# Decoder layer with attention, a gated mixer branch and routed experts

A Trainium2 kernel in Tile, and a series of changes to it. Each change is traced through the code, then its result is given.

Phase A computes modulation vectors, normalised activations, attention and a second mixer branch, then mixes them through `gate`, `proj` and the `w_out` loop into `xs`. Most weights arrive by DMA from SP, whose order is fixed by `tc.manual_schedule`, into `u8` tiles, and many are split into high and low `F32R` parts for three-matmul products. After `phase_a.close()`, the pools `mo`, `big2` and `b2` serve the experts: `h2_tiles` writes `gh`, `gl` and `h2r`, while `router` ranks the experts by token count. The generators `dense` and `stack` then stream expert weights in two interleaved streams, with `prep` gathering each stack's tokens, and `accumulate` adds the results into `xs`. Tile derives the semaphores, gives a tile its slot at its first write, and frees the slot after its last reader.

## The inputs

The reference program's inputs, by name, type and shape:

~~~text
x: float32 [1, 256, 2048]
c: float32 [1, 2048]
positions: int32 [1, 256]
w_ada: float32 [1, 2048, 12288]
b_ada: float32 [1, 12288]
norm_mix_g: float32 [1, 2048]
w_in: float32 [1, 2048, 9040]
q_a_norm_g: float32 [1, 512]
w_uq: float32 [1, 512, 1536]
kv_a_norm_g: float32 [1, 256]
w_ukv: float32 [1, 256, 2048]
q_norm_g: float32 [1, 192]
k_norm_g: float32 [1, 192]
conv_w: float32 [1, 4, 2048]
conv_b: float32 [1, 2048]
b_mlstm_gates: float32 [1, 2, 8]
mlstm_norm_g: float32 [1, 1024]
w_proj_a: float32 [1, 1024, 2048]
w_proj_b: float32 [1, 1024, 2048]
w_out: float32 [1, 2048, 2048]
norm_ffn_g: float32 [1, 2048]
w_group: float32 [1, 2048, 4]
b_group: float32 [1, 4]
w_router: float32 [1, 2048, 32]
b_router: float32 [1, 32]
w_gate_e: float32 [1, 32, 2048, 512]
w_up_e: float32 [1, 32, 2048, 512]
w_down_e: float32 [1, 32, 512, 2048]
~~~

## The kernel

This version passes the check below. Parts that the changes do not touch are left out, as marked.

~~~python
from contextlib import ExitStack
import numpy as np
import concourse.bass as bass
import concourse.tile as tile
from concourse import mybir
from concourse._compat import with_exitstack
F32 = mybir.dt.float32
F32R = mybir.dt.float32r
I32 = mybir.dt.int32
U32 = mybir.dt.uint32
AF = mybir.ActivationFunctionType
ALU = mybir.AluOpType
AX = mybir.AxisListType
PSUM = bass.MemoryType.PSUM
P = 128
T = 256
D = 2048
KT = D // P
H = 8
EPS = 1e-6
NE = 32
NEG = -1.0e30
HEAD_QK = 4
A2_BUFS = 40
TURN = [4, 9]
B2 = 12
AHEAD = 6
ADA_NUM, ADA_DEN = 3, 7
GATE_AHEAD = 4
HEAD_N = 7 + HEAD_QK
def _slots(*spec):
    out, n = {}, 0
    for name, w in spec:
        out[name] = slice(n, n + w)
        n += w
    return out, n
COLS, NCOLS = _slots(("b_ada", 96), ("mix_g", 16), ("qa_g", 4), ("kva_g", 2), ("qn_g", 1), ("qr_g", 1), ("kn_g", 1),
                     ("kr_g", 1), ("conv_w", 64), ("conv_b", 16), ("ml_g", 8), ("ffn_g", 16), ("gate_b", 16),
                     ("route_b", 36), ("inv", 1), ("cond", 16))
CONST, NCONST = _slots(("ident", 128), ("ones", 128), ("ustrict", 128), ("iota1", 128), ("giota", 32), ("eiota", 32),
                       ("ltmask", 32), ("static", 32), ("ecol", 1), ("scol", 1))
MASKS, NMASKS = _slots(("causal", 128), ("mask_st", 384), ("upper", 256), ("rot", 128), ("dup", 128), ("sel8", 64))
DENSE = 0
HEAVY = [("dense", 0), ("dense", 1), ("dense", 2), ("stack", 3, 1), ("stack", 4, 1), ("stack", 5, 1), ("stack", 6, 1)]
LIGHT = [("stack", 15, 4), ("stack", 19, 4), ("stack", 23, 4), ("stack", 27, 4), ("stack", 7, 2), ("stack", 9, 2),
         ("stack", 11, 2), ("stack", 13, 2)]
@with_exitstack
def decoder_layer_kernel(ctx, tc, xT, c, pos, cols_d, const_d, mask_d, w_ada, w_head, w_half, w_blk, w_mlv, w_pa, w_pb, w_out,
                         w_uq, w_ukv, w_rt, w_gu, w_dn, outT, probe=lambda *a: None):
    nc = tc.nc
    act, vec, pe, pool = nc.scalar, nc.vector, nc.tensor, nc.gpsimd
    ctx.enter_context(tc.manual_schedule(engines={mybir.EngineType.SP}))
    keep = ctx.enter_context(tc.tile_pool(name="keep", bufs=1))
    psum = ctx.enter_context(tc.tile_pool(name="psum", bufs=8, space=PSUM))
    big = ctx.enter_context(tc.tile_pool(name="big", bufs=9))
    w4 = ctx.enter_context(tc.tile_pool(name="w4", bufs=3))
    def bank(name):
        return psum.tile([P, 512], F32, name=name, tag="bank")
    def u8(name, dt=F32):
        return big.tile([P, 2048], dt, name=name, tag="u8")
    def flat(x):
        return x.rearrange("p a t -> p (a t)")
    def by2(x):
        return x.rearrange("p (a t) -> p a t", t=T)
    xs = keep.tile([P, KT, T], F32, name="xs")
    cols = keep.tile([P, NCOLS], F32, name="cols")
    const = keep.tile([P, NCONST], F32, name="const")
    mod = keep.tile([P, 96], F32, name="mod")
    gs = keep.tile([P, 2, KT], F32, name="gs")
    bada1 = keep.tile([P, 96], F32, name="bada1")
    epsc = keep.tile([P, 1], F32, name="epsc")
    rstd2 = keep.tile([P, T], F32, name="rstd2")
    lsb = keep.tile([36, T], F32, name="lsb")
    lcol = keep.tile([36, 1], F32, name="lcol")
    lg = keep.tile([P, 2, 40], F32, name="lg")
    def col(name, i=0, n=1, p0=0, p1=P):
        s = COLS[name].start + i
        return cols[p0:p1, s:s + n]
    def con(name, a=0, b=None, p1=P):
        s = CONST[name]
        return const[:p1, s.start + a:(s.stop if b is None else s.start + b)]
    ident, ones = con("ident"), con("ones")
    cond = u8("cond")
    nc.sync.dma_start(cond, c.to_broadcast([P, D]))
    nc.scalar.dma_start(cols, cols_d)
    nc.scalar.dma_start(const, const_d)
    act.activation(cond, cond, AF.Silu)
    for i in range(2):
        nc.sync.dma_start(xs[:, 8 * i:8 * i + 8], xT[:, 8 * i:8 * i + 8])
    vec.memset(epsc, EPS)
    pool.memset(lg, NEG)
    vec.tensor_scalar(bada1, col("b_ada", 0, 96), 1.0, None, op0=ALU.add)
    def ada(i):
        raw = u8("raw")
        nc.sync.dma_start(raw, w_ada[i])
        vec.scalar_tensor_tensor(raw, raw, 1.0, cond, op0=ALU.mult, op1=ALU.mult, accum_out=mod[:, i:i + 1])
    def ada_bias(a, b):
        vec.tensor_tensor(mod[:, a:b], mod[:, a:b], col("b_ada", a, b - a), op=ALU.add)
    def ada_gain(which, k0, k1, base, g):
        s = slice(base + k0, base + k1)
        if k1 - k0 == 1:
            vec.tensor_scalar(gs[:, which, k0:k1], mod[:, s], bada1[:, s], col(g, k0), op0=ALU.add, op1=ALU.mult)
        else:
            vec.tensor_tensor(gs[:, which, k0:k1], mod[:, s], bada1[:, s], op=ALU.add)
            vec.tensor_tensor(gs[:, which, k0:k1], gs[:, which, k0:k1], col(g, k0, k1 - k0), op=ALU.mult)
    def rsqrt(out, ssum, n):
        act.activation(out, ssum, AF.Ln, bias=epsc, scale=1.0 / n)
        act.activation(out, out, AF.Exp, scale=-0.5)
    phase_a = ExitStack()
    a1 = phase_a.enter_context(tc.tile_pool(name="a1", bufs=1))
    a2 = phase_a.enter_context(tc.tile_pool(name="a2", bufs=A2_BUFS))
    masks = a1.tile([P, NMASKS], F32, name="masks")
    nc.scalar.dma_start(masks, mask_d)
    def msk(name, a=0, b=None, p1=P):
        s = MASKS[name]
        return masks[:p1, s.start + a:(s.stop if b is None else s.start + b)]
    def t2(name, dt=F32):
        return a2.tile([P, 512], dt, name=name, tag="t2")
    def pair(name, dt=F32):
        return by2(t2(name, dt))
    def split(raw):
        n = raw.shape[-1]
        hi = w4.tile([P, 1024], F32R, name="whi", tag="whi")[:, :n]
        lo = w4.tile([P, 1024], F32R, name="wlo", tag="wlo")[:, :n]
        act.activation(hi, raw, AF.Copy)
        vec.tensor_tensor(lo, raw, hi.bitcast(F32), op=ALU.subtract)
        return hi, lo
    def split_act(src, name):
        hi, lo = pair(name + "h", F32R), pair(name + "l", F32R)
        act.activation(hi, src, AF.Copy)
        vec.tensor_tensor(lo, src, hi.bitcast(F32), op=ALU.subtract)
        return hi, lo
    def mm3(out, wh, wl, xh, xl, first, last):
        pe.matmul(out, wh, xh, start=first, stop=False)
        pe.matmul(out, wh, xl, start=False, stop=False)
        pe.matmul(out, wl, xh, start=False, stop=last)
    ssum = bank("ssum")
    acc = t2("acc")
# ... lines 139 to 146 left out
    rsqrt(rstd[:, :T], ssum[:, :T], D)
    hh = [u8("hh", F32R).rearrange("p (k t) -> p k t", t=T) for _ in range(2)]
    hl = [u8("hl", F32R).rearrange("p (k t) -> p k t", t=T) for _ in range(2)]
    def hhk(k):
        return hh[k // 8][:, k % 8]
    def hlk(k):
        return hl[k // 8][:, k % 8]
# ... lines 154 to 158 left out
    def step():
        while side:
            try:
                next(side[0])
                return
            except StopIteration:
                side.pop(0)
    def tick():
        ticks[0] += 1
        step()
        if headless[0] and rest_ada and (ticks[0] * ADA_NUM) // ADA_DEN > ((ticks[0] - 1) * ADA_NUM) // ADA_DEN:
            i = rest_ada.pop(0)
            ada(i)
            ada_done.get(i, lambda: None)()
    def emit():
        w, fn, after = pend.pop(0)
        fn(*w)
        if after:
            after()
        tick()
    def push(raw, fn, after=None):
        pend.append((split(raw), fn, after))
        if len(pend) > 1:
            emit()
    def flush():
        while pend:
            emit()
    def load(src):
        raw = u8("raw")
        nc.sync.dma_start(raw, src)
        return raw
    def push_block(raw, out, kt, xh, xl, after=None):
        for h in range(kt // 8):
            def fn(wh, wl, h=h):
                for k in range(8):
                    n = h * 8 + k
                    s = slice(k * P, (k + 1) * P)
                    mm3(out, wh[:, s], wl[:, s], xh(n), xl(n), n == 0, n == kt - 1)
            push(raw[:, h * 1024:(h + 1) * 1024], fn, after if h == kt // 8 - 1 else None)
    def evac(src, name, gain=None):
        t = t2(name)
        if gain:
            act.activation(t, src, AF.Identity, scale=col(gain))
        else:
            act.activation(t, src, AF.Copy)
        return by2(t)
    def square(src):
        t = t2("sq")
        act.activation(t, src, AF.Square)
        return by2(t)
    hb = [bank("hb") for _ in range((HEAD_N + 1) // 2)]
    hblk = [hb[i // 2][:, (i % 2) * T:(i % 2 + 1) * T] for i in range(HEAD_N)]
    part = {}
    def half_pair(src, half, after):
        raw = load(src[half])
        b = bank("hp")
        for i in range(2):
            push_block(raw[:, i * 1024:(i + 1) * 1024], b[:, i * T:(i + 1) * T], 8, lambda k: hhk(k + 8 * half),
                       lambda k: hlk(k + 8 * half), (lambda: after(b)) if i else None)
# ... lines 218 to 234 left out
    def keep_part(*keys):
        def after(bs):
            for key, b in zip(keys, bs if isinstance(bs, list) else [bs]):
                part[key] = t2("part")
                act.activation(part[key], b, AF.Copy)
        return after
    def add_part(*keys, then=None):
        def after(bs):
            for key, b in zip(keys, bs if isinstance(bs, list) else [bs]):
                vec.tensor_tensor(part[key], b, part[key], op=ALU.add)
            if then:
                then()
        return after
    def first_halves():
        for i in range(6):
            half_pair(w_half[i], 0, keep_part(("qk", i)))
            yield
        for nh in range(2):
            yield from v_half(nh, 0, keep_part(("v", nh, 0), ("v", nh, 1)))
        for i in range(4):
            half_pair(w_half[6 + i], 0, keep_part(("o", i)))
            yield
    trig = t2("trig")
    cs, sn = trig[:, :T], trig[:, T:]
    def rope_tables():
        pi = a2.tile([P, T], I32, name="pi", tag="t2")
# ... lines 261 to 275 left out
    cq, sqc, ckv, nar, qk = [], [], [], [], [None] * 8
    def conv(i, src):
        if qk[i // 2] is None:
            qk[i // 2] = pair("qk")
        t = qk[i // 2]
        y = t[:, i % 2]
        act.activation(y, src, AF.Identity, bias=col("conv_b", i), scale=col("conv_w", 48 + i))
        for s in (1, 2, 3):
            vec.scalar_tensor_tensor(y[:, s:], src[:, :T - s], col("conv_w", 16 * (3 - s) + i), y[:, s:],
                                     op0=ALU.mult, op1=ALU.add)
        if i % 2:
            act.activation(t, t, AF.Silu)
# ... lines 288 to 298 left out
    def after_head():
        headless[0] = True
        side.extend([head_out(), lora_norm(), k_rope()])
    rope_tables()
    def conv_pair(i):
        for j in range(2):
            conv(HEAD_QK + 2 * i + j, part["qk", i][:, j * T:(j + 1) * T])
            yield
# ... lines 307 to 325 left out
    vv, kro = [], []
    def rope(src, n):
        w = n * T
        rp = bank("rp")
        pe.matmul(rp[:, :w], msk("rot"), flat(src)[:, :w], start=True, stop=True)
        a, b = pair("ra"), pair("rb")
        for dst, s0, tr in ((a, src, cs), (b, by2(rp), sn)):
            vec.tensor_tensor(dst[:, :n], s0[:, :n], tr[:, None, :].to_broadcast([P, n, T]), op=ALU.mult)
        vec.tensor_tensor(a[:, :n], a[:, :n], b[:, :n], op=ALU.add)
        return a
    stat = {}
    SC = 192.0 ** -0.5
    def sel(h):
        return con("ident", h, h + 1, p1=8).to_broadcast([8, P])
# ... lines 340 to 352 left out
    def q_rope(i):
        yield
        qr[i] = rope(qr[i], 2)
        yield
    def q_gemm():
        for ch in (2, 0, 1):
            raw = load(w_uq[ch])
            for half in range(2):
                b = bank("qb")
                def fn(wh, wl, b=b):
                    for j in range(2):
                        for k in range(4):
                            s = slice(j * 512 + k * P, j * 512 + (k + 1) * P)
                            xh, xl = cn[k // 2]
                            mm3(b[:, j * T:(j + 1) * T], wh[:, s], wl[:, s], xh[:, k % 2], xl[:, k % 2], k == 0, k == 3)
                def after(b=b, ch=ch, half=half):
                    s = square(b)
                    if ch == 2:
                        qr[half], sqr[half] = evac(b, "qr", "qr_g"), s
                        side.append(q_rope(half))
                    else:
                        pr = 2 * ch + half
                        qn[pr] = evac(b, "qn", "qn_g")
                        side.append(head_stat("q", pr, s, sqr[pr // 2][:, pr % 2]))
# ... lines 377 to 388 left out
    rq = a1.tile([P, 2, 8], F32, name="rq")
    def qk_scale():
        rows = []
        for which in "qk":
            r = a2.tile([8, T], F32, name="rrow", tag="t2")
# ... lines 394 to 417 left out
            def fn(wh, wl, bs=bs):
                for i in range(4):
                    for k in range(2):
                        s = slice(i * 256 + k * P, i * 256 + (k + 1) * P)
                        mm3(bs[i // 2][:, (i % 2) * T:(i % 2 + 1) * T], wh[:, s], wl[:, s], xh[:, k], xl[:, k], k == 0, k == 1)
            def after(bs=bs, half=half):
                for i in range(2):
                    s = square(bs[i])
                    kn[2 * half + i] = evac(bs[i], "kn", "kn_g")
                    side.append(head_stat("k", 2 * half + i, s, kro[1]))
# ... lines 428 to 431 left out
            def fn(wh, wl, vb=vb):
                for k in range(2):
                    ns = slice(k * 512, k * 512 + 512)
                    for tt in range(2):
                        ts = slice(tt * P, (tt + 1) * P)
                        pe.matmul(vb[tt], xh[:, k, ts], wh[:, ns], start=k == 0, stop=False)
                        pe.matmul(vb[tt], xl[:, k, ts], wh[:, ns], start=False, stop=False)
                        pe.matmul(vb[tt], xh[:, k, ts], wl[:, ns], start=False, stop=k == 1)
            def after(vb=vb):
                row = []
                for tt in range(2):
                    v = t2("vv")
                    act.activation(v, vb[tt], AF.Copy)
                    row.append(v)
                vv.append(row)
            push(raw[:, nh * 1024:(nh + 1) * 1024], fn, after)
    def vslice(v, st, h):
        return v[h // 4][st][:, (h % 4) * P:(h % 4 + 1) * P]
    oT = [None] * 4
    def score(out, h, ts, ns):
        pr = h // 2
        pe.matmul(out, qn[pr][:, h % 2, ts], kn[pr][:, h % 2, ns], start=True, stop=False)
        pe.matmul(out, qr[pr // 2][:, pr % 2, ts], kr[pr][:, h % 2, ns], start=False, stop=True)
    def softmax(s, h0, nh, w, tt):
        sv = s.rearrange("p (h w) -> p h w", w=w)
        mx = a1.tile([P, 8], F32, name="mx", bufs=4)
# ... lines 458 to 508 left out
    def ml_v():
        for nh in range(2):
            def then(nh=nh):
                mlv[nh] = [part["v", nh, 0], part["v", nh, 1]]
            for _ in v_half(nh, 1, add_part(("v", nh, 0), ("v", nh, 1), then=then)):
                pass
    ml = {}
    def ml_gates():
        li = a1.tile([P, 2, 8], F32, name="li")
        lf = a1.tile([P, 6, 16], F32, name="lf")
# ... lines 519 to 555 left out
        acol = a1.tile([P, 2, 8], F32, name="acol")
        vec.tensor_tensor(acol, cb[:, 0:16].rearrange("p (a h) -> p a h", h=8), li, op=ALU.add)
        sc = [a2.tile([8, 384], F32, name=f"sc{i}", tag="t2") for i in range(2)]
# ... lines 559 to 565 left out
        m = a2.tile([8, 384], F32, name="mrow", tag="t2")
        vec.tensor_copy(m[:, 0:T], sc[i][:, P:])
        vec.tensor_copy(m[:, T:], sc[i][:, T:384])
        em = a2.tile([8, T], F32, name="em", tag="t2")
# ... lines 570 to 578 left out
    def ml_heads():
# ... lines 580 to 606 left out
        dn = a2.tile([8, T], F32, name="dn", tag="t2")
# ... lines 608 to 631 left out
    def pick(lst, i):
        return lambda k: lst[k // 2][i][:, k % 2]
    def pair_gemm(srcs, name, after):
        b = bank(name)
        for i in range(2):
            push_block(load(srcs[i]), b[:, i * T:(i + 1) * T], KT, hhk, hlk, (lambda: after(b)) if i else None)
    def proj_gemm(src, x, after):
        raw = load(src)
        b = bank("pjb")
        for i in range(2):
            push_block(raw[:, i * 1024:(i + 1) * 1024], b[:, i * T:(i + 1) * T], 8, pick(x, 0), pick(x, 1),
                       (lambda: after(b)) if i else None)
    firsts, n_first = first_halves(), 0
    for k in range(KT):
        ada(16 + k)
        ada(k)
        raw = u8("raw")[:, :HEAD_N * P]
        nc.sync.dma_start(raw, w_head[k])
        ada_gain(0, k, k + 1, 16, "mix_g")
        ada_bias(k, k + 1)
# ... lines 652 to 655 left out
        for j0, j1 in ((0, 6), (6, HEAD_N)):
            def fn(wh, wl, j0=j0, j1=j1, k=k):
                for j in range(j0, j1):
                    s = slice((j - j0) * P, (j - j0 + 1) * P)
                    mm3(hblk[j], wh[:, s], wl[:, s], hhk(k), hlk(k), k == 0 and j % 2 == 0,
                        k == KT - 1 and (j % 2 == 1 or j == HEAD_N - 1))
            push(raw[:, j0 * P:j1 * P], fn, after_head if k == KT - 1 and j1 == HEAD_N else None)
        while n_first < 14 * (k - 7) // 8:
            next(firsts)
            n_first += 1
    for _ in firsts:
# ... lines 667 to 674 left out
    def gate_out(pr):
        def then():
            so[pr] = part["o", pr]
            act.activation(so[pr], so[pr], AF.Sigmoid)
        return add_part(("o", pr), then=then)
# ... lines 680 to 684 left out
    def gate(i):
        store, pr = (mixed, i) if i < 8 else (gated, i - 8)
        def after(b):
            store[pr] = t2("mx")
            act.activation(store[pr], b, AF.Sigmoid)
        pair_gemm([w_blk[2 * i + j] for j in range(2)], "ga", after)
    def proj(i):
        pr = i % 8
        src, w = (oT, w_pa) if i < 8 else (hm, w_pb)
        def after(b):
            t = mixed[pr] if i < 8 else gated[pr]
            vec.tensor_tensor(t, b, t, op=ALU.mult)
            if i >= 8:
                vec.tensor_tensor(t, t, mixed[pr], op=ALU.add)
                mxs[pr] = split_act(by2(t), "mx")
        if pr == 0:
            while src[3] is None:
                step()
        proj_gemm(w[pr], src, after)
    for i in range(16 + GATE_AHEAD):
        if i < 16:
            gate(i)
        if i >= GATE_AHEAD:
            proj(i - GATE_AHEAD)
    probe("qn", *qn); probe("qr", *qr); probe("kn", *kn); probe("kr", *kr)
    probe("oTh", *[o[0] for o in oT]); probe("oTl", *[o[1] for o in oT])
    probe("qk", *qk)
    wr = a1.tile([P, KT * 36], F32, name="wr")
    nc.scalar.dma_start(wr, w_rt)
# ... lines 714 to 717 left out
    def prefetch():
        n = len(ahead)
        ahead.append(load(w_gu[DENSE, n] if n < 8 else w_dn[DENSE, n - 8]))
    def logit(n, xg):
        yield
        pe.matmul(lb[:36, :T + 1], wr[:, n * 36:(n + 1) * 36], xg[:, :T + 1], start=n == 0, stop=n == KT - 1)
    for n in range(KT):
        b = bank("wo")
        def after(b=b, n=n):
# ... lines 727 to 729 left out
            if 0 < n < KT - 1:
                pool.tensor_tensor(accs[:, :T], accs[:, :T], sq[:, :T], op=ALU.add)
            xg = t2("xg")
            vec.tensor_scalar(xg[:, :T], xs[:, n], gs[:, 1, n:n + 1], None, op0=ALU.mult)
            pool.tensor_copy(xg[:, T:T + 1], mod[:, 48 + n:49 + n])
            last[0] = sq
            side.append(logit(n, xg))
        push_block(load(w_out[n]), b[:, :T], KT, pick(mxs, 0), pick(mxs, 1), after)
        if n >= KT - 6:
            prefetch()
    while len(ahead) < AHEAD:
        prefetch()
    flush()
    while rest_ada:
        tick()
    sb2 = bank("ss2")
    pe.matmul(sb2[:, :T], ones, accs[:, :T], start=True, stop=False)
    pe.matmul(sb2[:, :T], ones, last[0][:, :T], start=False, stop=True)
    rsqrt(rstd2, sb2[:, :T], D)
    while side:
        step()
    act.activation(lcol, lb[:36, T:T + 1], AF.Copy)
    vec.tensor_tensor(lsb, lb[:36, :T], rstd2[:36], op=ALU.mult)
    vec.tensor_scalar(lsb, lsb, lcol, None, op0=ALU.add)
    probe("hmh", *[o[0] for o in hm]); probe("hml", *[o[1] for o in hm])
    probe("mxh", *[o[0] for o in mxs]); probe("mxl", *[o[1] for o in mxs])
    probe("mod", mod); probe("x1", xs)
    phase_a.close()
    mo = ctx.enter_context(tc.tile_pool(name="mo", bufs=1, reuse_waits="tile"))
    big2 = ctx.enter_context(tc.tile_pool(name="big2", bufs=7, reuse_waits="tile"))
    b2 = ctx.enter_context(tc.tile_pool(name="b2", bufs=B2, reuse_waits="tile"))
    def s2(name, dt=F32):
        return b2.tile([P, 512], dt, name=name, tag="t2b")
    def v8(name, dt=F32):
        return big2.tile([P, 2048], dt, name=name, tag="u8b")
    turn = [0, 1, 9]
    def fetch(src):
        turn[0] += 1
        raw = v8("rawb") if (turn[0] * turn[1]) // turn[2] > ((turn[0] - 1) * turn[1]) // turn[2] else u8("raw")
        nc.sync.dma_start(raw, src)
        return raw
    def load_gu(e, ch):
        if isinstance(e, int):
            return ahead[ch] if ch < len(ahead) else fetch(w_gu[e, ch])
        return fetch(w_gu[bass.ds(e, 1), ch].rearrange("a p k -> p (a k)"))
    def load_dn(e, ch):
        if isinstance(e, int):
            return ahead[ch + 8] if ch + 8 < len(ahead) else fetch(w_dn[e, ch])
        return fetch(w_dn[bass.ds(e, 1), ch].rearrange("a p k -> p (a k)"))
    def small(name, shape, dt=F32):
        return mo.tile(shape, dt, name=name)
    gh = [v8("gh", F32R).rearrange("p (k t) -> p k t", t=T) for _ in range(2)]
    gl = [v8("gl", F32R).rearrange("p (k t) -> p k t", t=T) for _ in range(2)]
    h2r = [v8("h2r") for _ in range(2)]
    def ghk(k):
        return gh[k // 8][:, k % 8]
    def glk(k):
        return gl[k // 8][:, k % 8]
    def h2_tiles():
        for k in range(KT):
            hp = s2("hp")
            vec.scalar_tensor_tensor(hp[:, :T], xs[:, k], gs[:, 1, k:k + 1], rstd2, op0=ALU.mult, op1=ALU.mult)
            act.activation(hp[:, T:], hp[:, :T], AF.Identity, bias=mod[:, 48 + k:49 + k])
            act.activation(ghk(k), hp[:, :T], AF.Identity, bias=mod[:, 48 + k:49 + k])
            vec.tensor_tensor(glk(k), hp[:, T:], ghk(k).bitcast(F32), op=ALU.subtract)
            if k % 4 == 0:
                rb = [bank("rb") for _ in range(2)]
            for tt in range(2):
                pe.transpose(rb[tt][:, (k % 4) * P:(k % 4 + 1) * P], hp[:, T + tt * P:T + (tt + 1) * P], ident)
            if k % 4 == 3:
                s = slice((k - 3) * P, (k + 1) * P)
                act.activation(h2r[0][:, s], rb[0], AF.Copy)
                vec.tensor_copy(h2r[1][:, s], rb[1])
            yield
    R = {}
    def router():
        tb = bank("tb")
        for tt in range(2):
            pe.transpose(tb[:, tt * P:tt * P + 36], lsb[:, tt * P:(tt + 1) * P], con("ident", 0, 36, p1=36))
        tv = tb[:, 0:T].rearrange("p (a c) -> p a c", c=P)
        rb = col("route_b", 0, 36)
        vec.tensor_tensor(lg[:, :, 0:4], tv[:, :, 0:4], rb[:, None, 0:4].to_broadcast([P, 2, 4]), op=ALU.add)
        vec.tensor_tensor(lg[:, :, 8:40], tv[:, :, 4:36], rb[:, None, 4:36].to_broadcast([P, 2, 32]), op=ALU.add)
        m8 = small("m8", [P, 2, 2, 8])
        i8 = small("i8", [P, 2, 2, 8], U32)
        f8 = small("f8", [P, 2, 2, 8])
        sc = small("sc", [P, 2, 8])
        ex = small("ex", [P, 2, 8])
        lm = small("lm", [P, 2, 32])
        for tt in range(2):
            vec.max(m8[:, 0, tt], lg[:, tt, 0:8])
            vec.max_index(i8[:, 0, tt], m8[:, 0, tt], lg[:, tt, 0:8])
        vec.tensor_copy(f8[:, 0], i8[:, 0])
        for tt in range(2):
            vec.tensor_scalar(lm[:, tt], con("giota"), f8[:, 0, tt, 0:1], -NEG, op0=ALU.is_equal, op1=ALU.mult)
        vec.scalar_tensor_tensor(lm, lm, NEG, lg[:, :, 8:40], op0=ALU.add, op1=ALU.add)
        for tt in range(2):
            vec.max(m8[:, 1, tt], lm[:, tt])
            vec.max_index(i8[:, 1, tt], m8[:, 1, tt], lm[:, tt])
        vec.tensor_copy(f8[:, 1], i8[:, 1])
        oh = small("oh", [P, 2, 2, 32])
        A = small("A", [P, 2, 32])
        cb = small("cb", [P, 2, 32])
        for tt in range(2):
            for j in range(2):
                vec.tensor_scalar(oh[:, j, tt], con("eiota"), f8[:, 1, tt, j:j + 1], None, op0=ALU.is_equal)
        vec.tensor_tensor(A, oh[:, 0], oh[:, 1], op=ALU.add)
        yield
# ... lines 838 to 840 left out
        for tt in range(2):
            pe.matmul(nb[:32, 32:33], A[:, tt], ones[:, 0:1], start=tt == 0, stop=tt == 1)
        cnt = small("cnt", [32, 33])
        rk = small("rk", [32, 64])
        rank = small("rank", [32, 1])
        perm = small("perm", [32, 32])
        vec.tensor_tensor(cnt[:, 0:32], nb[:32, 0:32], con("static", p1=32), op=ALU.add)
        vec.tensor_tensor(cnt[:, 32:33], nb[:32, 32:33], con("scol", p1=32), op=ALU.add)
        vec.scalar_tensor_tensor(rk[:, 0:32], cnt[:, 0:32], cnt[:, 32:33], con("ltmask", p1=32), op0=ALU.is_equal, op1=ALU.mult)
        vec.scalar_tensor_tensor(rk[:, 32:64], cnt[:, 0:32], cnt[:, 32:33], rk[:, 0:32], op0=ALU.is_gt, op1=ALU.add,
                                 accum_out=rank)
        vec.tensor_scalar(perm, con("eiota", p1=32), rank, None, op0=ALU.is_equal)
        yield
        ob = bank("ob")
        pe.matmul(ob[0:1, 0:32], con("ecol", p1=32), perm, start=True, stop=True)
        order = small("order", [1, 32], I32)
        vec.tensor_copy(order, ob[0:1, 0:32])
        R["order"] = order
        yield
        vec.tensor_scalar(sc[:, :, 0:1], m8[:, 0, :, 0:1], -1.0, None, op0=ALU.mult)
        for tt in range(2):
            act.activation(ex[:, tt], lg[:, tt, 0:8], AF.Exp, bias=sc[:, tt, 0:1], accum_out=sc[:, tt, 1:2])
        vec.reciprocal(sc[:, :, 1:2], sc[:, :, 1:2])
        vec.tensor_tensor(sc[:, :, 2:3], m8[:, 1, :, 1:2], m8[:, 1, :, 0:1], op=ALU.subtract)
        act.activation(sc[:, :, 3:4], sc[:, :, 2:3], AF.Exp)
        vec.tensor_scalar(sc[:, :, 4:5], sc[:, :, 3:4], 1.0, None, op0=ALU.add)
        vec.reciprocal(sc[:, :, 4:5], sc[:, :, 4:5])
        vec.tensor_tensor(sc[:, :, 5:6], sc[:, :, 1:2], sc[:, :, 4:5], op=ALU.mult)
        vec.tensor_tensor(sc[:, :, 6:7], sc[:, :, 5:6], sc[:, :, 3:4], op=ALU.mult)
        for tt in range(2):
            vec.tensor_scalar(cb[:, tt], oh[:, 0, tt], sc[:, tt, 5:6], None, op0=ALU.mult)
            vec.scalar_tensor_tensor(cb[:, tt], oh[:, 1, tt], sc[:, tt, 6:7], cb[:, tt], op0=ALU.mult, op1=ALU.add)
        probe("comb", cb)
        pb = bank("pb")
        us = con("ustrict")
        pe.matmul(pb[:, 0:32], us, A[:, 0], start=True, stop=True)
        pe.matmul(pb[:, 32:64], ones, A[:, 0], start=True, stop=False)
        pe.matmul(pb[:, 32:64], us, A[:, 1], start=False, stop=True)
        qp = small("qp", [P, 2, 2, 32])
        vec.scalar_tensor_tensor(qp[:, 0], pb[:, 0:64].rearrange("p (a e) -> p a e", e=32), 1.0, A, op0=ALU.add, op1=ALU.mult)
        vec.tensor_copy(qp[:, 1], cb)
        yield
        qT = small("qT", [32, 2, T])
        qb = bank("qb")
        for j in range(2):
# ... lines 886 to 888 left out
        yield
        qs = small("qs", [P, 2, 2, 32])
        sb = bank("sb")
        for j in range(2):
            for tt in range(2):
                o = (j * 2 + tt) * 32
                pe.matmul(sb[:, o:o + 32], qT[:, j, tt * P:(tt + 1) * P], perm, start=True, stop=True)
        vec.tensor_copy(qs, sb[:, 0:128].rearrange("p (j a e) -> p j a e", j=2, a=2))
        R.update(qs=qs, qT=qT, perm=perm)
        yield
    reg = {}
    def expert(r):
        if r not in reg:
            reg[r] = nc.sync.value_load(R["order"][0:1, r:r + 1], min_val=0, max_val=NE - 1)
        return reg[r]
    def accumulate(d, src):
        vec.scalar_tensor_tensor(xs[:, d], src, mod[:, 80 + d:81 + d], xs[:, d], op0=ALU.mult, op1=ALU.add)
    def halves(raw):
        return [split(raw[:, i * 1024:(i + 1) * 1024]) for i in range(2)]
    def ahead1(gen):
        prev = None
        for item in gen:
            if prev is not None:
                yield prev
            prev = item
        yield prev
    def dense(e, weight_sel):
        gb = [bank("gu") for _ in range(4)]
        def gu():
            for ch in range(8):
                raw = load_gu(e(), ch)
                for a in range(2):
                    yield 2 * ch + a, split(raw[:, a * 1024:(a + 1) * 1024])
        for k, (wh, wl) in ahead1(gu()):
            for f in range(4):
                for u in range(2):
                    s = slice(u * 512 + f * P, u * 512 + (f + 1) * P)
                    mm3(gb[f][:, u * T:(u + 1) * T], wh[:, s], wl[:, s], ghk(k), glk(k), k == 0 and u == 0,
                        k == KT - 1 and u == 1)
            yield 0.5
        cw = bank("cw")
        pe.matmul(cw[:, :T], weight_sel(), R["qT"][:, 1], start=True, stop=True)
        wt = s2("wt")
        act.activation(wt[:, :T], cw[:, :T], AF.Copy)
        at = []
        for f2 in range(2):
            t = s2("at")
            for j in range(2):
                dst = t[:, j * T:(j + 1) * T]
                g = gb[2 * f2 + j]
                act.activation(dst, g[:, :T], AF.Silu)
                vec.tensor_tensor(dst, g[:, T:], dst, op=ALU.mult)
                vec.tensor_tensor(dst, dst, wt[:, :T], op=ALU.mult)
            th, tl = s2("ath", F32R), s2("atl", F32R)
            act.activation(th, t, AF.Copy)
            vec.tensor_tensor(tl, t, th.bitcast(F32), op=ALU.subtract)
            at.append((th, tl))
        yield "act"
        def dn():
            for ch in range(4):
                raw = load_dn(e(), ch)
                for a in range(2):
                    yield 2 * ch + a, split(raw[:, a * 1024:(a + 1) * 1024])
        for n, (wh, wl) in ahead1(dn()):
            if n % 2 == 0:
                bs = [bank("dd") for _ in range(2)]
            for d in range(4):
                o = bs[d // 2][:, (d % 2) * T:(d % 2 + 1) * T]
                for j in range(2):
                    f = (n % 2) * 2 + j
                    s = slice(j * 512 + d * P, j * 512 + (d + 1) * P)
                    fs = slice(j * T, (j + 1) * T)
                    mm3(o, wh[:, s], wl[:, s], at[n % 2][0][:, fs], at[n % 2][1][:, fs], f == 0 and d % 2 == 0,
                        f == 3 and d % 2 == 1)
            if n % 2:
                for d in range(4):
                    accumulate(2 * (n - 1) + d, bs[d // 2][:, (d % 2) * T:(d % 2 + 1) * T])
            yield 0.5
    def prep(r0, E):
        C = P // E
        qs = R["qs"]
        G = s2("G")
        gt = [G[:, tt * P:(tt + 1) * P] for tt in range(2)]
        gw = [G[:, T + tt * P:T + (tt + 1) * P] for tt in range(2)]
        for tt in range(2):
            g3 = gt[tt].rearrange("p (e s) -> p e s", e=E)
            vec.tensor_tensor(g3, qs[:, 0, tt, r0:r0 + E, None].to_broadcast([P, E, C]),
                              con("iota1", 0, C)[:, None, :].to_broadcast([P, E, C]), op=ALU.is_equal)
            vec.tensor_tensor(gw[tt].rearrange("p (e s) -> p e s", e=E), g3,
                              qs[:, 1, tt, r0:r0 + E, None].to_broadcast([P, E, C]), op=ALU.mult)
        cb = bank("cb")
        for tt in range(2):
            pe.transpose(cb[:, tt * P:(tt + 1) * P], gw[tt], ident)
        gT = s2("gT", F32R)
        wc = mo.tile([P, 1], F32, name="wc", bufs=3)
        vec.tensor_reduce(wc, cb[:, :T], axis=AX.X, op=ALU.add)
        vec.tensor_scalar(gT[:, :T], cb[:, :T], 0.0, None, op0=ALU.is_gt)
        xg = [u8("xg", F32 if E > 1 else F32R) for _ in range(1 if E > 1 else 2)]
        for q in range(4):
            b = bank("xb")
            for i in range(4):
                k = 4 * q + i
                for tt in range(2):
                    pe.matmul(b[:, i * P:(i + 1) * P], h2r[tt][:, k * P:(k + 1) * P], gt[tt], start=tt == 0, stop=tt == 1)
            s = slice(q * 512, (q + 1) * 512)
            act.activation(xg[0][:, s], b, AF.Copy)
            if E == 1:
                vec.tensor_tensor(xg[1][:, s], b, xg[0][:, s].bitcast(F32), op=ALU.subtract)
        return xg, gT, wc
    def mm_wide(out, xh, xl, wh, wl, first, last):
        pe.matmul(out, xh, wh, start=first, stop=False)
        pe.matmul(out, xl, wh, start=False, stop=False)
        pe.matmul(out, xh, wl, start=False, stop=last)
    pre = {}
    def stack(r0, E):
        C = P // E
        xg, gT, wc = pre[r0]
        es = [expert(r0 + j) for j in range(E)]
        gu = [bank("gu") for _ in range(2)]
        def gu_chunks():
            for ch in range(8):
                raws = [load_gu(e, ch) for e in es]
                for a in range(2):
                    yield 2 * ch + a, ([split(raws[0][:, a * 1024:(a + 1) * 1024])] if E == 1 else
                                       [r[:, a * 1024:(a + 1) * 1024] for r in raws])
        for k, ws in ahead1(gu_chunks()):
            for u in range(2):
                us = slice(u * 512, (u + 1) * 512)
                if E == 1:
                    ks = slice(k * P, (k + 1) * P)
                    mm_wide(gu[u], xg[0][:, ks], xg[1][:, ks], ws[0][0][:, us], ws[0][1][:, us], k == 0, k == KT - 1)
                else:
                    for j in range(E):
                        pe.matmul(gu[u][j * C:(j + 1) * C, :], xg[0][:, k * P + j * C:k * P + (j + 1) * C], ws[j][:, us],
                                  start=k == 0, stop=k == KT - 1)
            yield 0.5 * E
        s = s2("s")
        act.activation(s, gu[0], AF.Silu)
        vec.scalar_tensor_tensor(s, gu[1], wc, s, op0=ALU.mult, op1=ALU.mult)
        yield "act"
        ab = bank("ab")
        for f in range(4):
            pe.transpose(ab[:, f * P:(f + 1) * P], s[:, f * P:(f + 1) * P], ident)
        aT = [s2("aT", F32 if E > 1 else F32R) for _ in range(1 if E > 1 else 2)]
        act.activation(aT[0], ab, AF.Copy)
        if E == 1:
            vec.tensor_tensor(aT[1], ab, aT[0].bitcast(F32), op=ALU.subtract)
        def dn_chunks():
            for ch in range(4):
                raws = [load_dn(e, ch) for e in es]
                yield ch, ([halves(raws[0])] if E == 1 else raws)
        def finish(ch, yb):
            yh, yl = s2("yh", F32R), s2("yl", F32R)
            act.activation(yh, yb, AF.Copy)
            vec.tensor_tensor(yl, yb, yh.bitcast(F32), op=ALU.subtract)
            return ch, yh, yl
        def combine(ch, yh, yl):
            for pr in range(2):
                ob = bank("ob")
                for i in range(2):
                    ds_ = slice((2 * pr + i) * P, (2 * pr + i + 1) * P)
                    o = ob[:, i * T:(i + 1) * T]
                    pe.matmul(o, yh[:, ds_], gT[:, :T], start=True, stop=False)
                    pe.matmul(o, yl[:, ds_], gT[:, :T], start=False, stop=True)
                for i in range(2):
                    accumulate(4 * ch + 2 * pr + i, ob[:, i * T:(i + 1) * T])
        done = None
        for ch, ws in dn_chunks():
            yb = bank("yb")
            for f in range(4):
# ... lines 1059 to 1063 left out
                else:
                    for j in range(E):
                        pe.matmul(yb[j * C:(j + 1) * C, :], aT[0][:, f * P + j * C:f * P + (j + 1) * C],
                                  ws[j][:, f * 512:(f + 1) * 512], start=f == 0, stop=f == 3)
            if done:
                combine(*done)
            done = finish(ch, yb)
            yield E
        combine(*done)
    route, tiles = router(), h2_tiles()
    first = dense(lambda: DENSE, lambda: con("ident", DENSE, DENSE + 1, p1=32).to_broadcast([32, P]))
    started = 0.0
    probe("h2T", *gh)
    for i in range(max(KT, 8)):
        next(route, None)
        if i < KT:
            next(tiles)
        if i in (0, 1, 2):
            started += next(first)
    def unit(u):
        if u[0] == "dense":
            r = u[1]
            return dense(lambda: expert(r), lambda: R["perm"][:, r:r + 1].to_broadcast([32, P]))
        return stack(u[1], u[2])
    def stream(units, gen=None):
        ready = lambda u: u[0] == "dense" or u[1] in pre
        for i in range(-1 if gen else 0, len(units)):
            if i >= 0:
                if not ready(units[i]):
                    pre[units[i][1]] = prep(*units[i][1:])
                gen = unit(units[i])
            for what in gen:
                if what != "act":
                    yield what
                elif i + 1 < len(units) and not ready(units[i + 1]):
                    pre[units[i + 1][1]] = prep(*units[i + 1][1:])
    heavy, light = stream(HEAVY, first), stream(LIGHT)
    n_heavy, n_light = 12.0 * (1 + len(HEAVY)), 12.0 * sum(u[2] for u in LIGHT)
    done_h, done_l = started, 0.0
    while heavy or light:
        if heavy and (not light or done_h / n_heavy <= done_l / n_light):
            got = next(heavy, None)
            done_h += got or 0
            if done_h >= 48:
                turn[1:] = TURN
            heavy = heavy if got else None
        else:
            got = next(light, None)
            done_l += got or 0
            light = light if got else None
    for i in range(4):
        nc.sync.dma_start(outT[:, 4 * i:4 * i + 4], xs[:, 4 * i:4 * i + 4])
_TWO_PI = 2.0 * np.pi
C1 = 6.28125
C2 = float(np.float32(np.floor((_TWO_PI - C1) * 2.0 ** 21) / 2.0 ** 21))
C3 = float(np.float32(_TWO_PI - C1 - C2))
def _constants():
    k = np.zeros((P, NCONST), np.float32)
    m = np.zeros((P, NMASKS), np.float32)
    def put(name, a):
        a = np.asarray(a, np.float32)
        dst, where = (k, CONST) if name in CONST else (m, MASKS)
        dst[:a.shape[0], where[name]] = a
# ... lines 1127 to 1142 left out
    put("sel8", np.tile(np.eye(8).reshape(1, 64), (P, 1)))
    put("iota1", np.tile(i + 1, (P, 1)))
    e = np.arange(NE)
    put("giota", np.tile(e // 8, (P, 1)))
    put("eiota", np.tile(e, (P, 1)))
    put("ltmask", e[None, :] < e[:, None])
    st = np.where(e == DENSE, -1.0e6, 0.0)
    put("static", np.tile(st, (NE, 1)))
    put("ecol", e[:, None])
    put("scol", st[:, None])
    return k, m
def _layout(v):
# ... lines 1155 to 1157 left out
    def blocks(w, nb=1):
        k, n = w.shape
        a = w.reshape(k // P, P, n // (P * nb), nb, P).transpose(2, 1, 3, 0, 4)
        return np.ascontiguousarray(a).reshape(n // (P * nb), P, -1)
# ... lines 1162 to 1183 left out
    def put(name, a):
        cols[:, COLS[name]] = a
# ... lines 1186 to 1200 left out
    put("inv", np.tile(inv, 4)[:, None])
    return {
# ... lines 1203 to 1218 left out
        "w_rt": wr.reshape(P, KT * 36),
        "w_gu": gu,
        "w_dn": dn,
    }
def kernel(**inputs):
# ... lines 1224 to 1227 left out
    for name, a in _layout(inputs).items():
        a = np.ascontiguousarray(a)
        arrays[f"in_{name}_dram"] = a
        args.append(nc.dram_tensor(f"in_{name}_dram", a.shape, mybir.dt.from_np(a.dtype), kind="ExternalInput").ap())
    args.append(nc.dram_tensor("out_0_dram", (P, KT, T), F32, kind="ExternalOutput").ap())
# ... lines 1233 to 1238 left out
~~~

## The check

Each version is built for the chip and then run in the instruction-level simulator with its race detector on. The run must end, and the outputs must be finite and agree with the reference within bounds. A version can fail by a data race (a PSUM bank conflict among them), a semaphore race, a deadlock, NaN or inf, wrong values, a read of memory that it has not written, or a refusal by the build. The simulator fills memory that was never written with NaN and refuses most reads of bytes that still belong to an earlier tile. Tile gives a tile its slot at its first write; tiles of one tag take their slots in the order in which the code first writes them, while other ready work may be reordered; a deadlock over slots is found when the kernel is built.

## Change 1, to the kernel above

~~~diff
--- before.py
+++ after.py
@@ -21,7 +21,7 @@
 NE = 32
 NEG = -1.0e30
 HEAD_QK = 4
-A2_BUFS = 40
+A2_BUFS = 38
 TURN = [4, 9]
 B2 = 12
 AHEAD = 6
@@ -756,7 +756,7 @@
     probe("mod", mod); probe("x1", xs)
     phase_a.close()
     mo = ctx.enter_context(tc.tile_pool(name="mo", bufs=1, reuse_waits="tile"))
-    big2 = ctx.enter_context(tc.tile_pool(name="big2", bufs=7, reuse_waits="tile"))
+    big2 = ctx.enter_context(tc.tile_pool(name="big2", bufs=6, reuse_waits="tile"))
     b2 = ctx.enter_context(tc.tile_pool(name="b2", bufs=B2, reuse_waits="tile"))
     def s2(name, dt=F32):
         return b2.tile([P, 512], dt, name=name, tag="t2b")
~~~

The change lowers `A2_BUFS` from 40 to 38 and the slot count of `big2` from 7 to 6. Two things are to be checked: whether 38 `t2` slots cover the tiles that phase A keeps live at once, and whether each `rawb` tile that `fetch` takes can get a `u8b` slot without waiting on a reader of `gh`, `gl` or `h2r` that depends on it.

In the printed mixing loop, `proj(8 + pr)` works beside `mixed` and `gated` tiles from `pr` upward and the `mxs` pairs made so far, at most 18 `t2` tiles together, besides the `hm` pairs it reads, against 38 slots. `phase_a.close()` then ends that pool, and what decides lies in `big2`, whatever phase A needs.

`gh`, `gl` and `h2r` are two tiles each. `h2_tiles` first writes all six before `stream` runs, which fills the six `u8b` slots. With `turn = [0, 1, 9]` the ninth `fetch` calls `v8("rawb")`. `first` still reads `ahead`, so fetches one to eight are chunks 0 and 1 of `stack(15, 4)`, and the ninth opens chunk 2.

This DMA waits for one of the six. `gh` and `gl` are read until `("dense", 2)`, whose weights come later on SP; `tc.manual_schedule` fixes SP's order, so those loads stand behind `rawb`. `h2r` is read by later `prep` calls, whose `xg` follows the stuck `raw` tiles in tag `u8`. No slot is ever freed: a deadlock.

Verdict: it deadlocks.

Result: the version deadlocked.

~~~text
DeadlockException: Deadlock detected!
Tile rawb_8255 (needed by I-8256, InstDMACopy from kernel.py::769) is waiting for a slot of tag 'u8b' of pool 'big2' (bufs=6); all of that tag's slots are held by gh_7757, gh_7758, gl_7759, gl_7760, h2r_7761, h2r_7762.
If the tiles on a line above must be live at the same time, raise bufs= for their tag or give some of them another tag.
  line 1233, in kernel: with tile.TileContext(nc) as tc:
~~~

## Change 2, to the kernel above

~~~diff
--- before.py
+++ after.py
@@ -22,8 +22,8 @@
 NEG = -1.0e30
 HEAD_QK = 4
 A2_BUFS = 40
-TURN = [4, 9]
 B2 = 12
+SKIP = [1, 1]
 AHEAD = 6
 ADA_NUM, ADA_DEN = 3, 7
 GATE_AHEAD = 4
@@ -852,9 +852,10 @@
         vec.tensor_scalar(perm, con("eiota", p1=32), rank, None, op0=ALU.is_equal)
         yield
         ob = bank("ob")
-        pe.matmul(ob[0:1, 0:32], con("ecol", p1=32), perm, start=True, stop=True)
-        order = small("order", [1, 32], I32)
-        vec.tensor_copy(order, ob[0:1, 0:32])
+        pe.matmul(ob[0:1, 0:32], con("ecol", p1=32), perm, start=True, stop=False)
+        pe.matmul(ob[0:1, 32:64], cnt[:, 32:33], perm, start=False, stop=True)
+        order = small("order", [1, 64], I32)
+        vec.tensor_copy(order, ob[0:1, 0:64])
         R["order"] = order
         yield
         vec.tensor_scalar(sc[:, :, 0:1], m8[:, 0, :, 0:1], -1.0, None, op0=ALU.mult)
@@ -983,7 +984,7 @@
         wc = mo.tile([P, 1], F32, name="wc", bufs=3)
         vec.tensor_reduce(wc, cb[:, :T], axis=AX.X, op=ALU.add)
         vec.tensor_scalar(gT[:, :T], cb[:, :T], 0.0, None, op0=ALU.is_gt)
-        xg = [u8("xg", F32 if E > 1 else F32R) for _ in range(1 if E > 1 else 2)]
+        xg = [u8("xg")] if E > 1 else [v8("xh", F32R), v8("xl", F32R)]
         for q in range(4):
             b = bank("xb")
             for i in range(4):
@@ -1073,13 +1074,13 @@
     route, tiles = router(), h2_tiles()
     first = dense(lambda: DENSE, lambda: con("ident", DENSE, DENSE + 1, p1=32).to_broadcast([32, P]))
     started = 0.0
-    probe("h2T", *gh)
     for i in range(max(KT, 8)):
         next(route, None)
         if i < KT:
             next(tiles)
         if i in (0, 1, 2):
             started += next(first)
+    probe("h2T", *gh)
     def unit(u):
         if u[0] == "dense":
             r = u[1]
@@ -1095,22 +1096,25 @@
             for what in gen:
                 if what != "act":
                     yield what
-                elif i + 1 < len(units) and not ready(units[i + 1]):
-                    pre[units[i + 1][1]] = prep(*units[i + 1][1:])
+                else:
+                    if i + 1 < len(units) and not ready(units[i + 1]):
+                        pre[units[i + 1][1]] = prep(*units[i + 1][1:])
+                    yield "act"
     heavy, light = stream(HEAVY, first), stream(LIGHT)
     n_heavy, n_light = 12.0 * (1 + len(HEAVY)), 12.0 * sum(u[2] for u in LIGHT)
-    done_h, done_l = started, 0.0
-    while heavy or light:
-        if heavy and (not light or done_h / n_heavy <= done_l / n_light):
-            got = next(heavy, None)
-            done_h += got or 0
-            if done_h >= 48:
-                turn[1:] = TURN
-            heavy = heavy if got else None
+    streams, total, done = [heavy, light], (n_heavy, n_light), [started, 0.0]
+    forced = []
+    while any(streams):
+        i = forced.pop(0) if forced else int(done[0] / total[0] > done[1] / total[1])
+        if not streams[i]:
+            i = 1 - i
+        got = next(streams[i], None)
+        if got == "act":
+            forced = [1 - i] * SKIP[i]
+        elif got:
+            done[i] += got
         else:
-            got = next(light, None)
-            done_l += got or 0
-            light = light if got else None
+            streams[i] = None
     for i in range(4):
         nc.sync.dma_start(outT[:, 4 * i:4 * i + 4], xs[:, 4 * i:4 * i + 4])
 _TWO_PI = 2.0 * np.pi
~~~

The change appends expert counts to `order`, moves the single-expert `xg` pair into `big2`, drops `TURN`, and makes `stream` yield "act" so the driver alternates streams there. Two things are to be checked: whether `xh` and `xl` can get `u8b` slots beside `gh`, `gl`, `h2r` and `rawb`, and whether the `start=False` matmul into `ob[0:1, 32:64]` overwrites rather than adds to old contents.

`gh`, `gl` and `h2r` hold six of seven `u8b` slots, and `turn` stays `[0, 1, 9]`, so until some of the six are freed every ninth fetch uses the seventh as `rawb`. A chunk has at most four fetches, so the reader of one `rawb` never needs the next one, and the slot comes back. `prep(3, 1)` makes the first `xh` and `xl` at the "act" of `("dense", 2)`, after the last `ghk` and `glk` matmuls, which free four slots. Later pairs are made after the previous pair's last `mm_wide`. Even two pairs, `h2r` and one `rawb` make 4 + 2 + 1 = 7.

The matmul into `ob[0:1, 0:32]` has `start=True`. By the Trainium skill's PSUM page it clears the written-bits of the whole bank in that quadrant, and a later matmul without the flag overwrites where the bit is clear. Columns 32 to 63 are therefore overwritten, and the copy reads 64 written columns.

In the driver, `if not streams[i]` turns to the other stream, so the loop ends when both are `None`.

Verdict: it passes the check.

Result: the version passed the check.

## Change 3, on top of change 2

This one passes the check and is taken as given; later changes start from it.

~~~diff
--- before.py
+++ after.py
@@ -763,19 +763,19 @@
     def v8(name, dt=F32):
         return big2.tile([P, 2048], dt, name=name, tag="u8b")
     turn = [0, 1, 9]
-    def fetch(src):
+    def fetch(src, cond=None):
         turn[0] += 1
         raw = v8("rawb") if (turn[0] * turn[1]) // turn[2] > ((turn[0] - 1) * turn[1]) // turn[2] else u8("raw")
-        nc.sync.dma_start(raw, src)
+        nc.sync.dma_start(raw, src, cond=cond)
         return raw
-    def load_gu(e, ch):
+    def load_gu(e, ch, cond=None):
         if isinstance(e, int):
             return ahead[ch] if ch < len(ahead) else fetch(w_gu[e, ch])
-        return fetch(w_gu[bass.ds(e, 1), ch].rearrange("a p k -> p (a k)"))
-    def load_dn(e, ch):
+        return fetch(w_gu[bass.ds(e, 1), ch].rearrange("a p k -> p (a k)"), cond)
+    def load_dn(e, ch, cond=None):
         if isinstance(e, int):
             return ahead[ch + 8] if ch + 8 < len(ahead) else fetch(w_dn[e, ch])
-        return fetch(w_dn[bass.ds(e, 1), ch].rearrange("a p k -> p (a k)"))
+        return fetch(w_dn[bass.ds(e, 1), ch].rearrange("a p k -> p (a k)"), cond)
     def small(name, shape, dt=F32):
         return mo.tile(shape, dt, name=name)
     gh = [v8("gh", F32R).rearrange("p (k t) -> p k t", t=T) for _ in range(2)]
@@ -852,10 +852,9 @@
         vec.tensor_scalar(perm, con("eiota", p1=32), rank, None, op0=ALU.is_equal)
         yield
         ob = bank("ob")
-        pe.matmul(ob[0:1, 0:32], con("ecol", p1=32), perm, start=True, stop=False)
-        pe.matmul(ob[0:1, 32:64], cnt[:, 32:33], perm, start=False, stop=True)
-        order = small("order", [1, 64], I32)
-        vec.tensor_copy(order, ob[0:1, 0:64])
+        pe.matmul(ob[0:1, 0:32], con("ecol", p1=32), perm, start=True, stop=True)
+        order = small("order", [1, 32], I32)
+        vec.tensor_copy(order, ob[0:1, 0:32])
         R["order"] = order
         yield
         vec.tensor_scalar(sc[:, :, 0:1], m8[:, 0, :, 0:1], -1.0, None, op0=ALU.mult)
~~~

## Change 4, on top of change 3

~~~diff
--- before.py
+++ after.py
@@ -852,9 +852,10 @@
         vec.tensor_scalar(perm, con("eiota", p1=32), rank, None, op0=ALU.is_equal)
         yield
         ob = bank("ob")
-        pe.matmul(ob[0:1, 0:32], con("ecol", p1=32), perm, start=True, stop=True)
-        order = small("order", [1, 32], I32)
-        vec.tensor_copy(order, ob[0:1, 0:32])
+        pe.matmul(ob[0:1, 0:32], con("ecol", p1=32), perm, start=True, stop=False)
+        pe.matmul(ob[0:1, 32:64], cnt[:, 32:33], perm, start=False, stop=True)
+        order = small("order", [1, 64], I32)
+        vec.tensor_copy(order, ob[0:1, 0:64])
         R["order"] = order
         yield
         vec.tensor_scalar(sc[:, :, 0:1], m8[:, 0, :, 0:1], -1.0, None, op0=ALU.mult)
@@ -901,6 +902,11 @@
         if r not in reg:
             reg[r] = nc.sync.value_load(R["order"][0:1, r:r + 1], min_val=0, max_val=NE - 1)
         return reg[r]
+    routed = {}
+    def used(r):
+        if r not in routed:
+            routed[r] = nc.sync.value_load(R["order"][0:1, 32 + r:33 + r], min_val=0, max_val=2 * T) != 0
+        return routed[r]
     def accumulate(d, src):
         vec.scalar_tensor_tensor(xs[:, d], src, mod[:, 80 + d:81 + d], xs[:, d], op0=ALU.mult, op1=ALU.add)
     def halves(raw):
@@ -1003,11 +1009,11 @@
     def stack(r0, E):
         C = P // E
         xg, gT, wc = pre[r0]
-        es = [expert(r0 + j) for j in range(E)]
+        es = [(expert(r0 + j), used(r0 + j)) for j in range(E)]
         gu = [bank("gu") for _ in range(2)]
         def gu_chunks():
             for ch in range(8):
-                raws = [load_gu(e, ch) for e in es]
+                raws = [load_gu(e, ch, n) for e, n in es]
                 for a in range(2):
                     yield 2 * ch + a, ([split(raws[0][:, a * 1024:(a + 1) * 1024])] if E == 1 else
                                        [r[:, a * 1024:(a + 1) * 1024] for r in raws])
@@ -1035,7 +1041,7 @@
             vec.tensor_tensor(aT[1], ab, aT[0].bitcast(F32), op=ALU.subtract)
         def dn_chunks():
             for ch in range(4):
-                raws = [load_dn(e, ch) for e in es]
+                raws = [load_dn(e, ch, n) for e, n in es]
                 yield ch, ([halves(raws[0])] if E == 1 else raws)
         def finish(ch, yb):
             yh, yl = s2("yh", F32R), s2("yl", F32R)
@@ -1073,13 +1079,13 @@
     route, tiles = router(), h2_tiles()
     first = dense(lambda: DENSE, lambda: con("ident", DENSE, DENSE + 1, p1=32).to_broadcast([32, P]))
     started = 0.0
+    probe("h2T", *gh)
     for i in range(max(KT, 8)):
         next(route, None)
         if i < KT:
             next(tiles)
         if i in (0, 1, 2):
             started += next(first)
-    probe("h2T", *gh)
     def unit(u):
         if u[0] == "dense":
             r = u[1]
~~~

The change restores the counts in `order`, loads them through `used`, makes each weight load in `stack` conditional on a nonzero count, and moves a probe. Two things are to be checked: whether `ob[0:1, 32:64]` gives each `stack` rank its expert's exact count within the `value_load` bounds, and whether a tile whose load is skipped holds readable, finite data when `stack` reads it.

The second matmul multiplies `cnt[:, 32:33]` by `perm`, whose column for rank `r` has a single 1, so column `32 + r` gets that expert's count. The `start=True` matmul before it clears the bank's written-bits, so nothing old is added. 256 tokens make two choices each, so a count lies in 0 to 512, which is `2 * T`. Only `DENSE` carries the -1.0e6, at rank 31, while `stack` reads ranks 3 to 30. The first place holds.

For an expert with no token, `used(r)` is false and the DMA in `fetch` writes nothing, although its tile, `u8("raw")` or on every ninth fetch `v8("rawb")`, was given a slot for it. While `gh`, `gl` and `h2r` hold six of the seven `u8b` slots, each `rawb` after the first takes the slot of the previous `rawb`; later too a `rawb` gets a slot that an earlier tile held, and so does a `raw` in `u8`. No other line fills the tile, and the matmuls in `stack` read `ws[j]` regardless of the count. They read bytes that still belong to that earlier tile, such as the previous `rawb`, which the simulator refuses.

The refusal is the simulator's rule: the weights of an earlier `rawb` are finite and would meet zero columns of `xg`, because `gt` has no 1 there.

Verdict: it reads memory that it has not written, or goes out of bounds.

Result: the version read memory that it had not written, or went out of bounds.

~~~text
RuntimeError: Attempt to read data for sbuf tensor rawb_11112 (id: 1268) accessed memory that's potentially conflicting with
  - rawb_10809 (line 764, id: 1242)
~~~
